# A change to a kernel

A Trainium2 kernel in raw Bass. Each change is traced through the code before it is run; then its result is given, and at the end why.

## The inputs

From the reference program:

~~~python
D_MODEL = 1024
BATCH = 1
SEQ = 256
DEPTH = 2
GRID_W = 64
CTX_LEN = 256
HEAD_DIM = 64
N_Q_HEADS = 8
N_KV_HEADS = 2
ATTN_WIDTH = N_Q_HEADS * HEAD_DIM
KV_WIDTH = 2 * N_KV_HEADS * HEAD_DIM
CONV_CH = D_MODEL - ATTN_WIDTH
CONF_K = 31
ROPE_AXIS_DIM = HEAD_DIM // 2
ROPE_THETA = 10000.0
Q_BLOCK = 128
EVEN_IN = ATTN_WIDTH + KV_WIDTH + 2 * CONV_CH
SC_K = 3
N_EXPERTS = 16
EC_CAPACITY = 2
EXPERT_FF = 1024
N_MOD = 6
EPS = 1e-6
N_EVEN = (DEPTH + 1) // 2
N_ODD = DEPTH // 2
DEPTH_2 = 1
CHUNK = 64
MEM_LEN = 256
MIX_WIDTH = D_MODEL
FOX_WIDTH = MIX_WIDTH // 2
FOX_HEAD_DIM = 64
FOX_HEADS = FOX_WIDTH // FOX_HEAD_DIM
GLA_WIDTH = MIX_WIDTH - FOX_WIDTH
GLA_HEADS = 4
GLA_VALUE_DIM = GLA_WIDTH // GLA_HEADS
GLA_KEY_DIM = GLA_VALUE_DIM // 2
GLA_KEY_WIDTH = GLA_HEADS * GLA_KEY_DIM
GLA_GATE_RANK = 16
GLA_TAU = 16.0
XATTN_HEADS = 4
XATTN_HEAD_DIM = D_MODEL // XATTN_HEADS
D_FF = 4 * D_MODEL
IN_WIDTH = sum(IN_SIZES)
_drawn_inputs = setup_inputs
def setup_inputs(seed=0):
    out = dict(first_inputs(seed))
    for name, value in second_inputs(seed + 1).items():
        if name != "x":
            out[name + "_2"] = value
    return out
def setup_inputs(seed=0):
    import zlib
    import numpy as np
    out = dict(_drawn_inputs(seed))
    spreads = {}
    factors = {'ev_q_g': 8.0,
     'ev_k_g': 8.0,
     'ev_conv_b': 6.248,
     'ev_ln_b': 8.0,
     'norm_mix_g_2': 3.071,
     'fox_b_f_2': 16.399,
     'fox_q_norm_g_2': 8.0,
     'fox_k_norm_g_2': 8.0,
     'gla_b_gate_2': 8.0,
     'gla_out_norm_g_2': 7.753,
     'norm_xattn_g_2': 8.0,
     'norm_mem_g_2': 8.0,
     'xattn_q_norm_g_2': 8.0,
     'xattn_k_norm_g_2': 8.0,
     'norm_mlp_g_2': 11.577}
    for name, (base, spread) in spreads.items():
        noise = np.random.default_rng([zlib.crc32(name.encode()), seed]).standard_normal(out[name].shape)
        drawn = base * np.exp(spread * noise) if base else spread * noise
        out[name] = jnp.asarray(drawn.astype(out[name].dtype))
    for name, factor in factors.items():
        out[name] = (out[name] * factor).astype(out[name].dtype)
    return out
~~~

## The kernel

This version passes the check below. Parts that the changes do not touch are left out, as marked.

~~~python
import numpy as np
import concourse.bass as bass
from concourse import mybir
from contextlib import ExitStack
F32 = mybir.dt.float32
I32 = mybir.dt.int32
F32R = mybir.dt.float32r
ACT = mybir.ActivationFunctionType
ALU = mybir.AluOpType
AX = mybir.AxisListType
P = 128
D = 1024
N = 256
NT = N // P
KD = D // P
EPS = 1e-6
HD = 64
NQ, NKV = 8, 2
AW = NQ * HD
CONVK = 31
CT = 4
PADW = N + CONVK - 1
# ... lines 23 to 36 left out
TRANSPOSED = [n for n in NORMS if n != "final"]
# ... lines 38 to 43 left out
    half = np.float32(32)
# ... lines 45 to 65 left out
FIRST = {}
_n = 0
for _name, _k in STREAM:
    FIRST[_name] = _n
# ... lines 70 to 85 left out
def build(nc, a):
    ctx = ExitStack()
    with ctx:
# ... lines 89 to 95 left out
        def sem(name):
            if name not in sems:
                sems[name] = ctx.enter_context(nc.semaphore(name))
            return sems[name]
# ... lines 100 to 102 left out
        xT_t = sb("xT", [P, KD * N])
# ... lines 104 to 113 left out
        mhalf = sb("mhalf", [P, NT])
        sil = sb("silu_c", [P, KD, 32])
        ones = sb("ones", [P, N])
        lnrow = sb("ln_row", [P, N])
        sm = sb("small", [P, 256])
        scr = sb("scratch", [P, 10496])
        ps = ctx.enter_context(nc.psum_tensor("ps", [P, 8, 512], F32))
# ... lines 121 to 126 left out
        xT = xT_t[:, :].rearrange("p (k n) -> p k n", k=KD)
        ident = cst[:, C_ID:C_ID + P]
        scan_mask = cst[:, C_SCAN:C_SCAN + N]
        def at(off, **dims):
            n = 1
            for v in dims.values():
                n *= v
            v = scr[:, off:off + n]
            if len(dims) == 1:
                return v
            names = " ".join(dims)
            return v.rearrange(f"p ({names}) -> p {names}", **dims)
# ... lines 139 to 141 left out
        qk = at(5632, t=NT, h=12, e=HD)
        vall = at(7168, t=4, e=128)
        gpad = at(7680, c=CT, n=PADW)
        sg = cacc = at(8824, c=CT, n=N)
        csq = at(5632, c=CT, n=N)
        cw = at(9848, c=CT, j=34)
        cwrow = at(8824, d=512)
        grow = at(9336, i=P)
        crow = at(9464, i=P)
        grow2 = gate_bc[0:2 * STEPS, 0:P * RUN]
        ada_b = at(9984, i=512)
        sq = rows_t[:, 0:1280].rearrange("p (t h e) -> p t h e", t=NT, h=10)
        sq_ctx = rows_t[:, 1280:1536].rearrange("p (t h e) -> p t h e", t=NT, h=2)
# ... lines 155 to 200 left out
        lf2 = lnrow[:, :]
# ... lines 202 to 209 left out
        memT = xT
# ... lines 211 to 247 left out
        def arrived(eng, i):
            eng.wait_ge(sem(f"slot{slot_of(i)}_loaded"), 16 * loads_until(i))
# ... lines 250 to 259 left out
        def whole(eng, name, j=0):
            used_up(eng, FIRST[name] + j)
        def slot8(i):
            return ring[:, slot_of(i), :].rearrange("p (k n) -> p k n", k=KD)
# ... lines 264 to 273 left out
        def flat(v):
            return v.rearrange("p a b -> p (a b)")
# ... lines 276 to 286 left out
        NORM_BANKS = {n: (4, 5, 6, 7) for n in TRANSPOSED}
# ... lines 288 to 306 left out
        FINAL_G = 6 + SCK
        GAINS = (7 + SCK) * KD
        NORM2 = 7 + SCK
# ... lines 310 to 317 stand in the diff
        MLP = [("up", 0)]
        for j in range(8):
            MLP += [("up", j + 1)] * (j < 7) + [("down", j)]
# ... lines 321 to 353 left out
        def low(eng, ops, i, only=(0, 1)):
# ... lines 355 to 361 left out
        def _(sp):
# ... lines 363 to 366 left out
            def columns(name, w, count, width=512, col0=0):
                v = w.rearrange("(k p) n -> p k n", k=KD)
                for j in range(count):
                    i, c = FIRST[name] + j, col0 + width * j
                    load(i, slot8(i)[:, :, 0:width], v[:, :, c:c + width])
# ... lines 372 to 376 left out
            def experts(loop):
                l, g0, g1, base = loop
                weights = [a[f"moe_w_{name}"][l] for name in ("gate", "up", "down")]
# ... lines 380 to 428 left out
            sp.dma_start(slot8(i)[:, :, 0:8], v[:, :, 1536:1544]).then_inc(sem("forget_cols"), 16)
            sp.dma_start(slot8(i)[:, :, 32:48], v[:, :, 2568:2584]).then_inc(sem(f"slot{slot_of(i)}_loaded"), 16)
# ... lines 431 to 447 left out
        def _(act):
# ... lines 449 to 463 left out
            def transposed(name, dst):
                v, bank, (scale, shift) = TRANSPOSED.index(name), NORM_BANKS[name], affine(name)
                if name in MODS:
                    act.wait_ge(sem("mod_cols"), MODS[name])
                for b in (1, 3):
                    act.wait_ge(sem("norm_T"), 4 * v + b + 1)
                    for k in (2 * b, 2 * b + 1):
                        src = ps[:, bank[b], 256 * (k % 2):256 * (k % 2) + 256]
# ... lines 472 to 478 left out
            def high(i, only=(0, 1)):
                arrived(act, i)
# ... lines 481 to 487 left out
            def norm_high(name, dst):
                v, bank, scale = TRANSPOSED.index(name), NORM_BANKS[name], affine(name)[0]
                for b in range(4):
                    act.wait_ge(sem("norm_T"), 4 * v + b + 1)
                    for k in (2 * b, 2 * b + 1):
                        last = nc.scalar.activation(dst[:, k, :], ps[:, bank[b], 256 * (k % 2):256 * (k % 2) + 256], ACT.Copy,
                                                    scale=scale[:, k:k + 1])
                    last.then_inc(sem("x_high"), 1)
            def columns_high(first, banks, dst):
                for b, bank in enumerate(banks):
                    act.wait_ge(sem("cols_ps"), first + b + 1)
                    nc.scalar.activation(flat(dst[:, 2 * b:2 * b + 2, :]), pb(bank), ACT.Copy).then_inc(sem("x_high"), 1)
            act.wait_ge(sem("x_in"), 16)
            squares("x", h, xT_rows)
            transposed("x", xT)
            act.dma_start(cwrow[0:CONVK, :], a["ev_conv_w"][0]).then_inc(sem("params_in"), 16)
            for j, n in enumerate(("ev_conv_b", "ev_ln_g", "ev_ln_b")):
                act.dma_start(cwrow[CONVK + j:CONVK + j + 1, :], a[n]).then_inc(sem("params_in"), 16)
            for j, n in enumerate(("ev_q_g", "ev_k_g")):
                act.dma_start(qkg[:, j, :], a[n][0].partition_broadcast(P)).then_inc(sem("params_in"), 16)
            act.dma_start(cst[:, C_FOX:], a["cst"][:, C_FOX:]).then_inc(sem("params_in"), 16)
            act.wait_ge(sem("ctx_in"), 16)
            squares("ctx", ctx_rows, by_token(flat(cT)))
# ... lines 511 to 518 stand in the diff
                nc.scalar.activation(qk[:, t, 0:NQ, :].rearrange("p (i w) e -> p w i e", w=2),
                                     pb(t).rearrange("p (w i e) -> p w i e", w=2, e=HD), ACT.Copy)\
                    .then_inc(sem("ev_rows"), 1)
            transposed("ctx", cT)
            for w, bank in ((0, 2), (1, 3)):
# ... lines 524 to 530 stand in the diff
                                         src[:, 0:128].rearrange("p (h e) -> p h e", e=HD), ACT.Copy)\
                        .then_inc(sem("ev_rows"), 1)
                    nc.scalar.activation(vall[:, 2 - 2 * w + t, :], src[:, 128:256], ACT.Copy).then_inc(sem("ev_rows"), 1)
                if not w:
                    act.wait_ge(sem("inverses"), 1)
                    nc.scalar.activation(sm[:, 24:44], sm[:, 24:44], ACT.Sqrt).then_inc(sem("roots"), 1)
            act.wait_ge(sem("inverses"), 2)
            nc.scalar.activation(sm[:, 44:48], sm[:, 44:48], ACT.Sqrt).then_inc(sem("roots"), 1)
            act.wait_ge(sem("ev_qkT_ps"), 1)
            for b in range(2):
                nc.scalar.activation(flat(qT[:, 2 * b:2 * b + 2, :]), pb(b), ACT.Copy).then_inc(sem("ev_qT"), 1)
            def ev_probs_T(m):
# ... lines 543 to 545 left out
                nc.scalar.activation(flat(pT[:, 1]), pb(5), ACT.Copy).then_inc(sem("ev_pT_act"), 1)
            for n in range(NT * NQ):
                act.wait_ge(sem("ev_max"), n + 1)
                if n >= 2:
                    act.wait_ge(sem("ev_pT_ps"), n - 1)
                nc.scalar.activation(pexp[:, n % 2, :], pb(n % 3), ACT.Exp, bias=sm[:, 64 + n:65 + n],
# ... lines 552 to 563 stand in the diff
                arrived(act, FIRST["ev_out"] + j)
                if j and p == 0:
                    act.wait_ge(sem("half_used"), 1)
                elif j:
                    whole(act, "ev_out", 0)
# ... lines 569 to 571 left out
            for c in range(CT):
                nc.scalar.activation(cacc[:, c, :], cacc[:, c, :], ACT.Silu, scale=cw[:, c, 32:33],
                                     bias=cw[:, c, 33:34]).then_inc(sem("cv_out"), 1)
            for b in range(2):
                c = slice(2 * b, 2 * b + 2)
                act.wait_ge(sem("cv_out"), 2 * b + 2)
                nc.scalar.activation(ev_x[0][0][:, c, :], cacc[:, c, :], ACT.Copy).then_inc(sem("x_high"), 1)
            for b in range(2):
                act.wait_ge(sem("ev_aT_ps"), b + 1)
                nc.scalar.activation(flat(ev_x[1][0][:, 2 * b:2 * b + 2, :]), pb(4 + b), ACT.Copy).then_inc(sem("x_high"), 1)
            act.wait_ge(sem("ev_pv"), NT * NQ)
# ... lines 583 to 585 left out
            def route(l):
                name = f"moe{l}"
                squares(name, h, route_junk[l], "h_ready", 4 * l + 3)
                transposed(name, xT)
# ... lines 590 to 593 left out
            def experts(loop):
                l, g0, g1, base = loop
                scale, shift = affine(f"moe{l}")
                with act.Fori(g0, g1) as g:
# ... lines 598 to 613 left out
                    nc.scalar.activation(flat(hT[:, 4:8, :]), pb(7), ACT.Copy).then_inc(sem("mo_hT_act"), 1)
# ... lines 615 to 622 left out
            def key_columns(j):
                act.wait_ge(sem("cols_ps"), 2 * j + 2)
                nc.scalar.activation(flat(memkT[:, 4 * j + 2:4 * j + 4, :]), pb(5 + 2 * j), ACT.Copy).then_inc(sem("cols"), 1)
            for j in range(2):
                if j:
                    key_columns(0)
                whole(act, ("wk", "wk_rest")[j])
# ... lines 630 to 669 left out
            for c in range(0, KD, 2):
                nc.scalar.activation(sc_hi[:, c:c + 2, :], xT[:, c:c + 2, :], ACT.Copy).then_inc(sem("x_high"), 1)
# ... lines 672 to 693 left out
            nc.scalar.activation(small_hi[1], slot8(N0)[:, 5:8, 0:48], ACT.Copy).then_inc(sem("w_high"), 1)
# ... lines 695 to 727 left out
            act.wait_ge(sem("inverses"), 4)
            nc.scalar.activation(sm[:, 32:64], sm[:, 32:64], ACT.Sqrt).then_inc(sem("roots"), 1)
            def scaled_rows(name, dst, banks, func=ACT.Copy):
                whole(act, name)
                for t in range(NT):
                    nc.scalar.activation(dst[:, t, :], pb(banks[t]), func, scale=row_scale[:, t:t + 1]).then_inc(sem("values"), 1)
            scaled_rows("w_gv", gv, (4, 5))
            high(FIRST["w_fv"])
            for w in range(2):
                act.wait_ge(sem("cols_ps"), 4 + 2 * w + 2)
                nc.scalar.activation(flat(fT[:, w, 2:4, :]), pb(FT[w][1]), ACT.Copy).then_inc(sem("cols"), 1)
# ... lines 739 to 815 left out
            for j in range(8):
# ... lines 817 to 819 left out
                for b in range(2):
                    last = nc.scalar.activation(flat(uT[:, j % 2, 2 * b:2 * b + 2, :]), pb(4 + 2 * (j % 2) + b), ACT.Relu)
# ... lines 822 to 829 left out
        def _(pool):
# ... lines 831 to 833 left out
            link(nc.gpsimd.memset(mhalf[:, :], -0.5))
            nc.gpsimd.memset(ones[:, :], 1.0).then_inc(sem("cleared"), 1)
            def store_gate(g):
                pool.wait_ge(sem("ada_rows"), g + 1)
                l, s = g // 3, g % 3 - 1
                for j in range(2):
                    r = 32 * (2 * s + j)
                    pool.dma_start(gate_dram[l, s:s + 1, 512 * j:512 * (j + 1)], flat(mrow[r:r + 1, g % 3]))\
                        .then_inc(sem(GATE_OUT[g]), 16)
# ... lines 843 to 845 left out
            def rms(name):
                u = NORMS.index(name)
                for t in range(NT):
                    c = slice(t, t + 1)
                    pool.wait_ge(sem("norm_ss"), 2 * u + t + 1)
                    link(nc.gpsimd.tensor_scalar(ms[:, u, c], ss[:, u, c], 1.0 / D, EPS, ALU.mult, ALU.add))
                    nc.gpsimd.tensor_tensor(rstd[:, u, c], ms[:, u, c], mhalf[:, c], ALU.pow).then_inc(sem("norm_rstd"), 1)
            rms("x")
# ... lines 854 to 860 stand in the diff
            for g in (4, 5):
                gates_stored(pool, g)
            load_gate(0, 1)
# ... lines 864 to 869 left out
            link(nc.gpsimd.tensor_scalar(ms[:, u, :], ms[:, u, :], XD * EPS, None, ALU.mult))
            for j in range(2):
                v = sm[:, 4 * j:4 * j + 4].rearrange("p (t w) -> p t w", t=NT)
                pool.wait_ge(sem("xk_ss"), 4 * j + 4)
                link(nc.gpsimd.tensor_tensor(v, v, ms[:, u, :].unsqueeze(2).broadcast_to([P, NT, 2]), ALU.add))
                link(nc.gpsimd.tensor_scalar(sm[:, 4 * j:4 * j + 4], sm[:, 4 * j:4 * j + 4], 1.0 / XD, None, ALU.mult))
                nc.gpsimd.tensor_tensor(sm[:, 32 + 4 * j:36 + 4 * j], sm[:, 4 * j:4 * j + 4], mhalf[:, 0:1].broadcast_to([P, 4]),
                                        ALU.pow).then_inc(sem("head_rstd"), 1)
# ... lines 878 to 913 left out
            pool.dma_start(flat(NB), nb_dram.rearrange("h n -> (h n)").partition_broadcast(P)).then_inc(sem("forget_sums_io"), 16)
            pool.wait_ge(sem("small2_in"), SMALL2 * 16)
            pool.wait_ge(sem("values"), 4)
            link(nc.gpsimd.tensor_tensor(gr, gr, glag.unsqueeze(1).broadcast_to([P, NT, 512]), ALU.mult))
            mask = cst[:, C_FOX:C_FOX + P].unsqueeze(1).broadcast_to([P, FOXH, P])
            pool.wait_ge(sem("params_in"), PARAMS * 16)
            pool.wait_ge(sem("forget_sums_io"), 32)
            pool.wait_ge(sem("fqk_normed"), 1)
            nc.gpsimd.tensor_tensor(NB0, NB[:, :, 0:P], mask, ALU.add).then_inc(sem("nb_masked"), 1)
# ... lines 923 to 932 left out
            nc.gpsimd.tensor_tensor(NB[:, :, P:N], NB[:, :, P:N], mask, ALU.add).then_inc(sem("nb_masked"), 1)
# ... lines 934 to 955 left out
        def _(dve):
# ... lines 957 to 977 left out
            def norm_low(name, hi):
                v, bank, scale = TRANSPOSED.index(name), NORM_BANKS[name], affine(name)[0]
                for b in range(4):
                    dve.wait_ge(sem("x_high"), 4 * SPLIT_INPUTS.index(name) + b + 1)
                    for k in (2 * b, 2 * b + 1):
                        last = nc.vector.scalar_tensor_tensor(xT_r[:, k, :], ps[:, bank[b], 256 * (k % 2):256 * (k % 2) + 256],
# ... lines 984 to 986 left out
            def columns_low(name, first, banks, lo, hi):
                for b, bank in enumerate(banks):
                    dve.wait_ge(sem("x_high"), 4 * SPLIT_INPUTS.index(name) + first + b + 1)
                    nc.vector.tensor_tensor(flat(lo[:, 2 * b:2 * b + 2, :]), pb(bank), flat(hi[:, 2 * b:2 * b + 2, :]).bitcast(F32),
                                            ALU.subtract).then_inc(sem("x_split"), 1)
            def ada_rows(g, bank):
# ... lines 993 to 997 left out
                nc.vector.tensor_copy(flat(mrow[:, g % 3]), pb(bank)).then_inc(sem("ada_rows"), 1)
            def mod_cols(g, bank):
                dve.wait_ge(sem("mod_T"), g + 1)
                v = pb(bank).rearrange("p (b s j c) -> p s j b c", b=4, s=2, c=32)
# ... lines 1002 to 1005 left out
                def scale(name, s, gain, cond=0):
                    return nc.vector.scalar_tensor_tensor(k_order(acol[:, SCALE[name], :]), v[:, s, :, :, cond], 1.0,
                                                          k_order(gcol[:, gain, :]), ALU.add, ALU.mult)
# ... lines 1009 to 1019 left out
            def tile_whole(n, name, j, t):
                if j == 1 and t == 0:
                    dve.wait_ge(sem("tile_0_whole"), n + 1)
                else:
                    whole(dve, name, j)
            def add_gated(n, name, banks, rows=rows):
                for j in range(2):
                    s = slice(512 * j, 512 * j + 512)
                    for t in range(NT):
                        tile_whole(n, name, j, t)
                        nc.vector.tensor_tensor(rows[:, t, s], pb(banks[2 * j + t]), gate_bc[:, s], ALU.mult)\
                            .then_inc(sem("gate_used"), 1)
                        dve.wait_ge(sem("gate_used"), 4 * n + 2 * j + t + 1)
                        nc.vector.tensor_tensor(h[:, t, s], h[:, t, s], rows[:, t, s], ALU.add).then_inc(sem("h_ready"), 1)
            def add_plain(n, name, banks):
                for j in range(2):
                    for t in range(NT):
                        s = slice(512 * j, 512 * j + 512)
                        tile_whole(n, name, j, t)
                        nc.vector.tensor_tensor(h[:, t, s], h[:, t, s], pb(banks[2 * j + t]), ALU.add)\
                            .then_inc(sem("h_ready"), 1)
            dve.wait_ge(sem("gains_ps"), 1)
            nc.vector.tensor_copy(flat(gcol[:, :, :]), ps[:, 1, 0:GAINS + 2 * KD]).then_inc(sem("gain_cols"), 1)
            for l in range(2):
                nc.vector.tensor_reduce(stack[:, l, :], ident.rearrange("p (j l e) -> p l e j", j=4, l=2)[:, l], AX.X, ALU.add)
            normed("x", h, rows)
            ada_rows(0, 0)
            dve.wait_ge(sem("gain_cols"), 1)
            nc.vector.tensor_tensor(gcol[:, GAIN["mix2"], :], gcol[:, GAIN["mix2"], :], gcol[:, FINAL_G, :], ALU.mult)
# ... lines 1049 to 1068 stand in the diff
                    k, c = taps_left.pop(0)
                    if k:
                        dve.wait_ge(sem("conv"), tap_of[c])
                        ins = nc.vector.scalar_tensor_tensor(cacc[:, c, :], gpad[:, c, k:k + N], cw[:, c, k:k + 1],
                                                             cacc[:, c, :], ALU.mult, ALU.add)
                    else:
                        ins = nc.vector.tensor_scalar(cacc[:, c, :], gpad[:, c, 0:N], cw[:, c, 0:1], cw[:, c, 31:32],
# ... lines 1076 to 1082 stand in the diff
            taps(TAPS_KV)
            def head_norms(ready, h0, h1, squares, s0):
                n = NT * (h1 - h0)
                v = qk[:, :, h0:h1, :]
                dve.wait_ge(sem("ev_rows"), ready)
                link(nc.vector.tensor_tensor(squares, v, v, ALU.mult))
                link(nc.vector.tensor_reduce(sm[:, s0:s0 + n].rearrange("p (t h) -> p t h", t=NT), squares, AX.X, ALU.add))
                link(nc.vector.tensor_scalar(sm[:, s0:s0 + n], sm[:, s0:s0 + n], 1.0 / HD, EPS, ALU.mult, ALU.add))
                nc.vector.reciprocal(sm[:, 24 + s0:24 + s0 + n], sm[:, s0:s0 + n]).then_inc(sem("inverses"), 1)
                dve.wait_ge(sem("roots"), 1 + s0 // 20)
                hr = sm[:, 24 + s0:24 + s0 + n].rearrange("p (t h) -> p t h", t=NT).unsqueeze(3)
                link(nc.vector.tensor_tensor(v, v, hr.broadcast_to([P, NT, h1 - h0, HD]), ALU.mult))
            def head_gains(t, h0, h1, w):
                return nc.vector.tensor_tensor(qk[:, t, h0:h1, :], qk[:, t, h0:h1, :],
                                               qkg[:, w:w + 1, :].broadcast_to([P, h1 - h0, HD]), ALU.mult)
            head_norms(6, 0, 10, sq, 0)
            for t in range(NT):
                link.mark(head_gains(t, 0, NQ, 0))
                link.mark(head_gains(t, NQ, 10, 1))
            link.wait()
            for t in range(NT):
                cos = cst[:, C_COS + 32 * t:C_COS + 32 * t + 32].unsqueeze(1).broadcast_to([P, 10, 32])
                sin = cst[:, C_SIN + 32 * t:C_SIN + 32 * t + 32].unsqueeze(1).broadcast_to([P, 10, 32])
# ... lines 1106 to 1113 left out
                nc.vector.tensor_tensor(x2, rc, rd, ALU.add).then_inc(sem("ev_rope"), 1)
# ... lines 1115 to 1121 left out
            def attn_rows(t):
                dve.wait_ge(sem("ev_pv"), NQ * (t + 1))
                link(nc.vector.reciprocal(sm[:, 112 + 8 * t:120 + 8 * t], sm[:, 96 + 8 * t:104 + 8 * t]))
                for w in range(2):
                    nc.vector.tensor_tensor(attn[:, t, 256 * w:256 * w + 256].rearrange("p (i e) -> p i e", e=HD),
                                            pb(6 + t).rearrange("p (i w e) -> p w i e", w=2, e=HD)[:, w],
                                            sm[:, 112 + 8 * t:120 + 8 * t].rearrange("p (i w) -> p w i", w=2)[:, w]
                                            .unsqueeze(2).broadcast_to([P, 4, HD]), ALU.mult)\
                        .then_inc(sem("ev_attn"), 1)
# ... lines 1131 to 1142 stand in the diff
            for n in range(NT * NQ):
                dve.wait_ge(sem("ev_s"), n + 1)
                nc.vector.tensor_reduce(sm[:, 64 + n:65 + n], pb(n % 3), AX.X, ALU.max, negate=True)\
                    .then_inc(sem("ev_max"), 1)
                if n % 2 == 1:
# ... lines 1148 to 1150 left out
                    nc.vector.tensor_copy(flat(pT[:, 0]), pb(4)).then_inc(sem("ev_pT_dve"), 1)
                if n % 4 == 1 and n > 1:
                    mod_cols(1 + n // 4, 3)
                taps(TAPS_LOOP)
                if n % 4 == 0 and n:
# ... lines 1156 to 1166 stand in the diff
            def ev_low(j, p):
                n, w, lo, hi = ev_half(j, p)
                dve.wait_ge(sem("w_high"), n + 1)
                nc.vector.tensor_tensor(lo, w, hi.bitcast(F32), ALU.subtract).then_inc(sem("w_split"), 1)
            ev_low(0, 0)
            for p in range(2):
                for b in range(2):
                    hi, lo = (flat(v[:, 2 * b:2 * b + 2, :]) for v in ev_x[p])
                    dve.wait_ge(sem("x_high"), 2 * p + b + 1)
                    nc.vector.tensor_tensor(lo, pb(4 + b) if p else flat(cacc[:, 2 * b:2 * b + 2, :]), hi.bitcast(F32),
# ... lines 1177 to 1184 left out
            def route(l):
# ... lines 1186 to 1193 left out
                transposed(name, xT)
# ... lines 1195 to 1198 left out
                for t in range(NT):
                    link.mark(nc.vector.scalar_tensor_tensor(aff[:, t, :], ps[:, 1, E * t:E * (t + 1)], rstd[:, u, t:t + 1],
                                                             router_bias, ALU.mult, ALU.add))
# ... lines 1202 to 1204 left out
                link(nc.vector.reciprocal(sm[:, 134:136], sm[:, 132:134]))
                nc.vector.tensor_tensor(aff, aff, sm[:, 134:136].unsqueeze(2).broadcast_to([P, NT, E]), ALU.mult)\
# ... lines 1207 to 1214 left out
                link(nc.vector.tensor_tensor_scan(rank[0:E, :], ones[0:E, :], smaskE[0:E, :], 0.0, ALU.mult, ALU.add))
# ... lines 1216 to 1219 left out
                link(nc.vector.tensor_copy(flat(rankT), ps[:, 2, 0:NT * E]))
                def lists(t, e0, e1):
                    iota = cst[:, C_IOTA:C_IOTA + CAP].unsqueeze(1).broadcast_to([P, e1 - e0, CAP])
                    return nc.vector.tensor_tensor(onehot[:, t, CAP * e0:CAP * e1].rearrange("p (e c) -> p e c", c=CAP), iota,
                                                   rankT[:, t, e0:e1].unsqueeze(2).broadcast_to([P, e1 - e0, CAP]), ALU.is_equal)
# ... lines 1225 to 1231 left out
                grp = cst[0:E, C_GRP:C_GRP + GROUPS].unsqueeze(2).broadcast_to([E, GROUPS, N])
                for v, src in ((0, rank), (1, affT)):
                    ins = nc.vector.tensor_tensor(RA[0:E, :, v, :], src[0:E, :].unsqueeze(1).broadcast_to([E, GROUPS, N]),
                                                  grp, ALU.mult)
                ins.then_inc(sem("mo_lists"), 1)
            def experts(loop):
                l, g0, g1, base = loop
                scale, shift = affine(f"moe{l}")
                with dve.Fori(g0, g1) as g:
# ... lines 1241 to 1258 left out
                    nc.vector.tensor_copy(flat(hT[:, 0:4, :]), pb(6)).then_inc(sem("mo_hT_dve"), 1)
# ... lines 1260 to 1267 left out
                    for i in range(4):
                        dve.wait_ge(sem("mo_comb"), 4 * n + i + 2)
                        t, s = i // 2, slice(512 * (i % 2), 512 * (i % 2) + 512)
                        nc.vector.tensor_tensor(h[:, t, s], h[:, t, s], pb((6, 7, 4, 5)[i]), ALU.add).then_inc(sem("mo_h"), 1)
# ... lines 1272 to 1278 left out
            def key_columns(j):
                dve.wait_ge(sem("cols_ps"), 2 * j + 1)
                nc.vector.tensor_copy(flat(memkT[:, 4 * j:4 * j + 2, :]), pb(4 + 2 * j)).then_inc(sem("cols"), 1)
# ... lines 1282 to 1394 left out
            nc.vector.scalar_tensor_tensor(flat(ex[:, 0]), flat(glog), -1.0, flat(glog), ALU.mult, ALU.max).then_inc(sem("gate_abs"), 1)
# ... lines 1396 to 1398 left out
            nc.vector.tensor_tensor_scan(lf2r, ones[0:FOXH, :], lfr, 0.0, ALU.mult, ALU.add).then_inc(sem("lf_cum"), 1)
# ... lines 1400 to 1408 left out
            for j, dst in enumerate((gqT, gkT)):
                nc.vector.tensor_tensor(dst, pb(1 + j).rearrange("p (r n) -> p r n", r=2),
                                        scale_bc.unsqueeze(1).broadcast_to([P, 2, N]), ALU.mult).then_inc(sem("gqk"), 1)
# ... lines 1412 to 1439 left out
            nc.vector.reciprocal(sm[:, 32:64], sm[:, 0:32]).then_inc(sem("inverses"), 1)
# ... lines 1441 to 1443 left out
            dve.wait_ge(sem("roots"), 4)
# ... lines 1445 to 1464 left out
            for w in range(2):
                dve.wait_ge(sem("cols_ps"), 4 + 2 * w + 1)
                nc.vector.tensor_copy(flat(fT[:, w, 0:2, :]), pb(FT[w][0])).then_inc(sem("cols"), 1)
# ... lines 1468 to 1510 left out
            for g in range(2):
                b = 2 * g
                dve.wait_ge(sem("cols_ps"), 12 + b + 1)
                nc.vector.tensor_tensor(xqT[:, 2 * b:2 * b + 2, :], pb(XQT[b]).rearrange("p (k n) -> p k n", k=2),
                                        xqg.unsqueeze(2).broadcast_to([P, 2, N]), ALU.mult).then_inc(sem("cols"), 1)
# ... lines 1516 to 1530 left out
                for t in range(NT):
                    r = sm[:, 112 + 4 * g:116 + 4 * g].rearrange("p (h t) -> p t h", t=NT)[:, t]
                    nc.vector.tensor_tensor(rows[:, t, 512 * g:512 * g + 512].rearrange("p (h e) -> p h e", e=XD),
                                            pb(XO[g] + t).rearrange("p (h e) -> p h e", e=XD),
                                            r.unsqueeze(2).broadcast_to([P, 2, XD]), ALU.mult).then_inc(sem("xo"), 1)
# ... lines 1536 to 1553 left out
            for t in range(NT):
                if t == 0:
                    dve.wait_ge(sem("tile_0_whole"), 5)
                else:
                    whole(dve, "mlp", len(MLP) - 1)
                for j in range(2):
                    s = slice(512 * j, 512 * j + 512)
                    nc.vector.scalar_tensor_tensor(h[:, t, s], pb(2 * t + j), ms[:, u, t:t + 1], h[:, t, s], ALU.mult, ALU.add)\
                        .then_inc(sem("h_ready"), 1)
        @block.tensor
        def _(pe):
            mm = nc.tensor.matmul
            def used(ins):
                ins.then_inc(sem("chunks_used"), 1)
            def ada(g, c, bank):
                i = ada_chunk(g, c)
                arrived(pe, i)
                for k in (0, 1, 2)[:3 if c == 1 else 2]:
                    for j in range(4):
                        r = 4 * g + j
                        lhs, rhs = (sil[:, 2 * c + k, :], slot2(i)[:, k, 512 * j:512 * (j + 1)]) if k < 2 else \
                            (ident[:, r:r + 1].broadcast_to([P, 32]), ada_b)
                        last = mm(ps[32 * j:32 * j + 32, bank, :], lhs, rhs, start=(c == k == 0), stop=(c == 3 and k == 1))
                used(last)
            def ada_columns(g, bank):
                pe.wait_ge(sem("ada_rows"), g + 1)
                for b in range(4):
                    src = run_slice(flat(mrow[:, g % 3]), b) if g % 3 else mrow[:, g % 3, b, :]
                    last = nc.tensor.transpose(ps[:, bank, P * b:P * (b + 1)], src, ident)
                last.then_inc(sem("mod_T"), 1)
            def transposes(name, src, ready="norm_rows", first=None, step=1):
                v, bank = TRANSPOSED.index(name), NORM_BANKS[name]
                first = 2 * NORMED.index(name) + 1 if first is None else first
                for t in range(NT):
                    if ready:
                        pe.wait_ge(sem(ready), first + step * t)
                    for k in range(KD):
                        cols = run_slice(src[:, t, :], k) if name in ("moe0", "moe1") else src[:, t, P * k:P * (k + 1)]
                        last = nc.tensor.transpose(ps[:, bank[k // 2], 256 * (k % 2) + P * t:256 * (k % 2) + P * (t + 1)],
# ... lines 1593 to 1595 left out
            def router_shift(l, bank):
                pe.wait_ge(sem("first_params_in"), 6 * 16)
                for k in range(KD):
                    last = mm(ps[:, bank, 0:E], mcol[:, SHIFT[f"moe{l}"], k:k + 1].broadcast_to([P, P]), wr[:, l, k, :],
# ... lines 1600 to 1603 left out
            def to_rows(i, lhs, banks, width=512, col=0):
                for t in range(NT):
                    for k in range(KD):
# ... lines 1607 to 1616 stand in the diff
                for n, (x, y) in enumerate(((0, 1), (1, 0), (0, 0))):
                    last = mm(out, lhs[x], rhs[y], start=start and n == 0, stop=stop and n == 2)
                return last
            def split_block(i, half, t, kk, x, bank, order=(0, 1)):
# ... lines 1621 to 1623 left out
                return split_product(pb(bank), (x[0][:, k, s], x[1][:, k, s]), (hi[:, c], lo[:, c]),
                                     half == order[0] and kk == 0, half == order[1] and kk == 3)
            def split_half(i, half, x, banks, last_half=False, order=(0, 1), waits=None):
                for t in range(NT):
                    for kk in range(4):
                        if waits and t == 0 and kk % 2 == 0:
                            input_split(waits[0], waits[1] + kk // 2)
                        last = split_block(i, half, t, kk, x, banks[t], order)
# ... lines 1632 to 1634 left out
            def split_rows(i, x, banks, last_chunk=False, waits=None):
                for half in range(2):
                    split_half(i, half, x, banks, last_chunk and half == 1, waits=waits and (waits, 2 * half)).then_inc(sem("w_halves_used"), 1)
            def split_columns(i, x, banks, waits=None):
                for half, (n, w, lo, hi) in enumerate(halves(i)):
                    pe.wait_ge(sem("w_split"), SC_SPLITS + n + 2)
                    for c in range(2):
                        s = slice(P * c, P * (c + 1))
                        for k in range(KD):
                            if waits and half == c == k % 2 == 0:
                                input_split(waits, k // 2)
                            last = split_product(ps[:, banks[half], N * c:N * (c + 1)], (hi[:, k, s], lo[:, k, s]),
# ... lines 1647 to 1650 left out
            def row_transposes(src, banks, ks=range(KD)):
                for k in ks:
                    for t in range(NT):
                        last = nc.tensor.transpose(ps[:, banks[k // 2], N * (k % 2) + P * t:N * (k % 2) + P * (t + 1)],
# ... lines 1655 to 1676 left out
            def kv_rows(bank, lhs):
                i = FIRST["ev_kv"]
                for t in range(NT):
                    for k in range(KD):
# ... lines 1681 to 1696 stand in the diff
            pe.wait_ge(sem("gpad"), 2)
            pe.wait_ge(sem("cv_gate"), 2)
# ... lines 1699 to 1705 stand in the diff
            for c in range(4):
                ada(1, c, 3)
            pe.wait_ge(sem("ev_rope"), 4)
# ... lines 1709 to 1722 left out
            def ev_scores(n):
# ... lines 1724 to 1726 left out
                mm(pb(n % 3), qT[64 * w:64 * w + 64, i, P * t:P * (t + 1)], kT[64 * w:64 * w + 64, :],
# ... lines 1728 to 1735 left out
            def ev_values(n):
                t, i, w = n // 8, n % 8 // 2, n % 2
                pe.wait_ge(sem(("ev_pT_dve", "ev_pT_act")[w]), n // 2 + 1)
                for s in range(4):
                    last = mm(ps[:, 6 + t, 64 * (n % 8):64 * (n % 8) + 64], pT[:, w, s, :], vall[:, s, 64 * w:64 * w + 64],
                              start=(s == 0), stop=(s == 3))
                last.then_inc(sem("ev_pv"), 1)
            def cv_sums(n):
# ... lines 1744 to 1754 stand in the diff
            ev_scores(1)
            for n in range(NT * NQ):
# ... lines 1757 to 1768 stand in the diff
                    ada(2 + n // 4, c, 3)
            ev_values(NT * NQ - 1)
            pe.wait_ge(sem("ev_attn"), 4)
# ... lines 1772 to 1779 left out
            pe.wait_ge(sem("ev_p"), NT * NQ)
            router_shift(0, 2)
            ada_columns(5, 3)
            pe.wait_ge(sem("ev_p"), NT * NQ)
            pe.wait_ge(sem("roots"), 3)
            for j in range(2):
                for p in range(2):
# ... lines 1787 to 1798 left out
                    if p:
                        used(last)
                    else:
                        last.then_inc(sem("half_used"), 1)
            def route(l):
# ... lines 1804 to 1806 left out
                for k in range(KD):
                    j = k % 4
                    last = mm(ps[32 * j:32 * j + 32, 0, 0:N], lf[:, E * (k + 7 * l):E * (k + 7 * l) + 32], xT[:, k, :],
# ... lines 1810 to 1812 left out
                for t in range(NT):
                    last = mm(ps[:, 1, E * t:E * (t + 1)], parts[:, P * t:P * (t + 1)], stack[:, l, :], start=True, stop=True)
# ... lines 1815 to 2251 left out
~~~

## The check

Each version is built for the chip and then run in the instruction-level simulator with its race detector on. The run must end, and the outputs must be finite and agree with the reference within bounds. A version can fail by a data race, a semaphore race, a deadlock, NaN or inf, wrong values, a read of memory that it has not written, or a refusal by the build. The simulator fills memory that was never written with NaN and refuses most reads of bytes that still belong to an earlier tile.

## Change 1, to the kernel above

~~~diff
--- before.py
+++ after.py
@@ -310,8 +310,8 @@
         cw1 = gcol[:, 6:6 + SCK, :].rearrange("p j c -> p c j")
         PARAMS = 7
         SMALL2 = 9
-        LN_AT = 10
-        TAPS_Q, TAPS_KV, TAPS_LOOP = 35, 12, 8
+        TAPS_FIRST, TAPS_Q, TAPS_KV, TAPS_LOOP = 40, 30, 14, 8
+        MEAN_AT, CENTER_AT, SQUARE_AT, VAR_AT, SCALE_AT = 5, 8, 9, 10, 12
         GO = (WO[0], FS)
         GATHER = (6, 7, 2, 3)
         OUT_BLOCKS_AT = (0, 1, 2, 3, 4, 6, 8, 9, 11, 12, 13, 14)
@@ -511,8 +511,11 @@
             for l in range(2):
                 act.dma_start(wr[:, l].rearrange("p (k j) e -> p k j e", j=RUN), a["moe_w_r"][l].rearrange("(k p j) e -> p k j e", p=P, j=RUN)).then_inc(sem("first_params_in"), 16)
             act.dma_start(glam[:, :], a["cst_i"]).then_inc(sem("first_params_in"), 16)
-            whole(act, "ev_gate")
             for j in range(2):
+                if j:
+                    whole(act, "ev_gate")
+                else:
+                    act.wait_ge(sem("ev_part"), 2)
                 nc.scalar.activation(flat(sg[:, 2 * j:2 * j + 2, :]), pb(6 + j), ACT.Sigmoid).then_inc(sem("cv_gate"), 1)
             whole(act, "ev_q")
             for t in range(NT):
@@ -524,7 +527,7 @@
                 if w:
                     whole(act, "ev_kv")
                 else:
-                    act.wait_ge(sem("own_kv"), 1)
+                    act.wait_ge(sem("ev_part"), 3)
                 for t in range(NT):
                     src = ps[:, bank, 256 * t:256 * t + 256]
                     nc.scalar.activation(qk[:, t, 8 + 2 * w:10 + 2 * w, :],
@@ -552,12 +555,9 @@
                                      accum_out=sm[:, 96 + n:97 + n]).then_inc(sem("ev_p"), 1)
                 if n % 2 == 0 and n >= 2:
                     ev_probs_T(n - 1)
-                if n == LN_AT:
+                if n == SQUARE_AT:
                     act.wait_ge(sem("cv_centered"), 1)
                     nc.scalar.activation(flat(csq), flat(cacc), ACT.Square).then_inc(sem("cv_sq"), 1)
-                if n == LN_AT + 1:
-                    act.wait_ge(sem("inverses"), 3)
-                    nc.scalar.activation(lnrow[:, :], lnrow[:, :], ACT.Sqrt).then_inc(sem("roots"), 1)
             ev_probs_T(NT * NQ - 1)
             def ev_high(j, p):
                 n, w, lo, hi = ev_half(j, p)
@@ -854,7 +854,11 @@
             rms("ctx")
             store_gate(1)
             load_gate(0, 0)
-            for g in (2, 4, 5):
+            store_gate(2)
+            pool.wait_ge(sem("inverses"), 3)
+            nc.gpsimd.tensor_tensor(lnrow[:, :], lnrow[:, :], mhalf[:, 0:1].broadcast_to([P, N]), ALU.pow)\
+                .then_inc(sem("roots"), 1)
+            for g in (4, 5):
                 store_gate(g)
             rms("moe0")
             pool.wait_ge(sem("gate_used"), 4)
@@ -1049,20 +1053,21 @@
             mod_cols(0, 0)
             transposed("x", xT)
             normed("ctx", ctx_rows, ctx_rows)
-            dve.wait_ge(sem("cw_ps"), 1)
-            nc.vector.tensor_copy(flat(cw), ps[:, 2, 0:CT * 34]).then_inc(sem("cw"), 1)
             dve.wait_ge(sem("params_in"), PARAMS * 16)
             link.mark(nc.vector.tensor_scalar(qkg[:, 0, :], qkg[:, 0, :], float(HD) ** -0.5, None, ALU.mult))
             edge = CONVK // 2
             link.mark(nc.vector.memset(gpad[:, :, 0:edge], 0.0))
             link(nc.vector.memset(gpad[:, :, edge + N:PADW], 0.0))
-            whole(dve, "ev_u")
-            for j in range(2):
+            def gated(j):
+                if j:
+                    whole(dve, "ev_u")
+                else:
+                    dve.wait_ge(sem("ev_part"), 1)
                 dve.wait_ge(sem("cv_gate"), j + 1)
                 nc.vector.tensor_tensor(gpad[:, 2 * j:2 * j + 2, edge:edge + N],
                                         pb(4 + j).rearrange("p (c n) -> p c n", c=2), sg[:, 2 * j:2 * j + 2, :], ALU.mult)\
                     .then_inc(sem("gpad"), 1)
-            taps_left = [(k, c) for k in range(CONVK) for c in range(CT)]
+            taps_left = [(k, 2 * j + c) for j in range(2) for k in range(CONVK) for c in range(2)]
             TAPS, tap_of = len(taps_left), {}
             def taps(n):
                 for _ in range(min(n, len(taps_left))):
@@ -1076,7 +1081,13 @@
                                                       ALU.mult, ALU.add)
                     ins.then_inc(sem("conv"), 1)
                     tap_of[c] = TAPS - len(taps_left)
+            gated(0)
+            dve.wait_ge(sem("cw_ps"), 1)
+            nc.vector.tensor_copy(flat(cw), ps[:, 2, 0:CT * 34]).then_inc(sem("cw"), 1)
             dve.wait_ge(sem("cw"), 1)
+            dve.wait_ge(sem("gpad"), 1)
+            taps(TAPS_FIRST)
+            gated(1)
             dve.wait_ge(sem("gpad"), 2)
             taps(TAPS_Q)
             transposed("ctx", cT)
@@ -1131,12 +1142,12 @@
             mu = lnrow[:, :].unsqueeze(1).broadcast_to([P, CT, N])
             def ln_center():
                 dve.wait_ge(sem("cv_sum"), 1)
-                link(nc.vector.tensor_scalar(lnrow[:, :], ps[:, 6, 0:N], 1.0 / 512, None, ALU.mult))
+                link(nc.vector.tensor_scalar(lnrow[:, :], ps[:, 7, 0:N], 1.0 / 512, None, ALU.mult))
                 nc.vector.tensor_tensor(cacc, cacc, mu, ALU.subtract).then_inc(sem("cv_centered"), 1)
-            def ln_inverse():
+            def ln_var():
                 dve.wait_ge(sem("cv_sum"), 2)
-                link(nc.vector.tensor_scalar(lnrow[:, :], ps[:, 6, N:2 * N], 1.0 / 512, EPS, ALU.mult, ALU.add))
-                nc.vector.reciprocal(lnrow[:, :], lnrow[:, :]).then_inc(sem("inverses"), 1)
+                nc.vector.tensor_scalar(lnrow[:, :], ps[:, 6, N:2 * N], 1.0 / 512, EPS, ALU.mult, ALU.add)\
+                    .then_inc(sem("inverses"), 1)
             def ln_scale():
                 dve.wait_ge(sem("roots"), 3)
                 nc.vector.tensor_tensor(cacc, cacc, mu, ALU.mult).then_inc(sem("cv_norm"), 1)
@@ -1156,11 +1167,11 @@
                     ada_rows(1 + n // 4, 3)
                 if n == NQ + 1:
                     attn_rows(0)
-                if n == LN_AT:
+                if n == CENTER_AT:
                     ln_center()
-                if n == LN_AT + 1:
-                    ln_inverse()
-                if n == LN_AT + 2:
+                if n == VAR_AT + 2:
+                    ln_var()
+                if n == SCALE_AT + 2:
                     ln_scale()
             ada_rows(5, 3)
             attn_rows(1)
@@ -1607,10 +1618,10 @@
                         last = mm(ps[:, banks[t], col:col + width], lhs[:, k, P * t:P * (t + 1)], slot8(i)[:, k, 0:width],
                                   start=(k == 0), stop=(k == KD - 1))
                 return last
-            def to_columns(i, rhs, banks):
-                for c in range(4):
+            def two_columns(i, half, rhs, bank):
+                for c in range(2 * half, 2 * half + 2):
                     for k in range(KD):
-                        last = mm(ps[:, banks[c // 2], N * (c % 2):N * (c % 2 + 1)], slot8(i)[:, k, P * c:P * (c + 1)],
+                        last = mm(ps[:, bank, N * (c % 2):N * (c % 2 + 1)], slot8(i)[:, k, P * c:P * (c + 1)],
                                   rhs[:, k, :], start=(k == 0), stop=(k == KD - 1))
                 return last
             def split_product(out, lhs, rhs, start, stop):
@@ -1681,16 +1692,17 @@
                         last = mm(ps[:, bank, 256 * t:256 * t + 256], lhs[:, k, P * t:P * (t + 1)], slot8(i)[:, k, 0:256],
                                   start=(k == 0), stop=(k == KD - 1))
                 return last
-            i = FIRST["ev_u"]
-            arrived(pe, i)
-            used(to_columns(i, xT, (4, 5)))
+            u, gate = FIRST["ev_u"], FIRST["ev_gate"]
+            arrived(pe, u)
+            two_columns(u, 0, xT, 4).then_inc(sem("ev_part"), 1)
+            arrived(pe, gate)
+            two_columns(gate, 0, xT, 6).then_inc(sem("ev_part"), 1)
             pe.wait_ge(sem("params_in"), PARAMS * 16)
             for c in range(CT):
                 last = nc.tensor.transpose(ps[:, 2, 34 * c:34 * c + 34], cwrow[0:34, P * c:P * (c + 1)], ident[0:34, 0:34])
             last.then_inc(sem("cw_ps"), 1)
-            i = FIRST["ev_gate"]
-            arrived(pe, i)
-            used(to_columns(i, xT, (6, 7)))
+            used(two_columns(u, 1, xT, 5))
+            used(two_columns(gate, 1, xT, 7))
             i = FIRST["ev_q"]
             arrived(pe, i)
             used(to_rows(i, xT, (0, 1)))
@@ -1699,7 +1711,7 @@
             transposes("ctx", ctx_rows)
             arrived(pe, FIRST["ev_kv"])
             pe.wait_ge(sem("cw"), 1)
-            kv_rows(2, xT).then_inc(sem("own_kv"), 1)
+            kv_rows(2, xT).then_inc(sem("ev_part"), 1)
             normed_columns("ctx")
             used(kv_rows(3, cT))
             pe.wait_ge(sem("ev_rows"), 10)
@@ -1744,11 +1756,12 @@
                 if n == 0:
                     pe.wait_ge(sem("conv"), CT * CONVK)
                     pe.wait_ge(sem("cleared"), 3)
+                    pe.wait_ge(sem("cv_gate"), 2)
+                else:
                     pe.wait_ge(sem("ev_attn"), 2)
-                else:
                     pe.wait_ge(sem("cv_sq"), 1)
                 for c in range(CT):
-                    last = mm(ps[:, 6, N * n:N * (n + 1)], ones[:, 0:P], (cacc, csq)[n][:, c, :],
+                    last = mm(ps[:, 7 - n, N * n:N * (n + 1)], ones[:, 0:P], (cacc, csq)[n][:, c, :],
                               start=(c == 0), stop=(c == CT - 1))
                 last.then_inc(sem("cv_sum"), 1)
             ev_scores(0)
@@ -1757,12 +1770,16 @@
                 if n + 2 < NT * NQ:
                     ev_scores(n + 2)
                 ev_transposed(n)
+                if n == NQ + 1:
+                    pe.wait_ge(sem("cv_centered"), 1)
                 if n:
                     ev_values(n - 1)
                 if n % 4 == 0 and n:
                     ada_columns(1 + n // 4, 3)
-                if n in (LN_AT, LN_AT + 1):
-                    cv_sums(n - LN_AT)
+                if n == MEAN_AT:
+                    cv_sums(0)
+                if n == VAR_AT:
+                    cv_sums(1)
                 if n % 4 == 1:
                     pe.wait_ge(sem("mod_cols"), 2 + n // 4)
                 for c in ((), (0,), (1,), (2, 3))[n % 4]:
~~~

### Trace

1. The hunks, in order.
 - Constants: `LN_AT` goes; `TAPS_FIRST, TAPS_Q, TAPS_KV, TAPS_LOOP = 40, 30, 14, 8` and five `*_AT` indices arrive.
 - ACT: the sigmoid into `sg` for j=0 waits on `ev_part` 2 instead of `whole(act, "ev_gate")`. `own_kv` becomes `ev_part` 3. The Sqrt of `lnrow` goes; the Square moves to n=9.
 - Pool: a pow on `lnrow` waits `inverses` 3 and raises `roots`.
 - DVE: `gated(j)` per half of `gpad`; the `cw` copy moves after `gated(0)`; taps go channel pair by channel pair; the mean is read from bank 7; `ln_var` replaces `ln_inverse`.
 - PE: `two_columns` fills banks 4, 6, then the `cwrow` transposes into bank 2, then banks 5, 7. `cv_sums(0)` goes to bank 7 at n=5 and `cv_sums(1)` to bank 6 at n=10, with a `cv_centered` wait at n=9.

2. `ev_part` counts. The increments are: u half 0 (1), gate half 0 (2), `kv_rows(2, xT)` (3), all on PE matmuls, which complete in program order by the Trainium skill's page on TensorE. DVE waits 1, ACT waits 2 and 3. No other printed increment exists, so each value names one event.

3. Chunk counting. `used` still fires for u first and gate second, as before. `arrived(pe, gate)` now comes before `used` of u, so two ring slots must be held at once. The slot count is left out. `whole(dve, "ev_u")` for j=1 follows the matmuls into bank 5, and `whole(act, "ev_gate")` those into bank 7.

4. What does the j=0 sigmoid overwrite? `sg = cacc = at(8824, c=CT, n=N)` covers scratch columns 8824 to 9848. For j=0, `sg[:, 0:2, :]` covers 8824 to 9336 on all 128 partitions. `cwrow = at(8824, d=512)` covers exactly 8824 to 9336, on partitions 0 to 33: the convolution taps, bias and layer-norm rows that ACT's DMAs bring in.

5. Who reads `cwrow`, and when? PE does: `nc.tensor.transpose(ps[:, 2, 34 * c:34 * c + 34], cwrow[0:34, P * c:P * (c + 1)], ...)` for c=0..3, after `pe.wait_ge(sem("params_in"), PARAMS * 16)`. In the new order PE runs u half 0, gate half 0 (`ev_part` becomes 2), then that wait, then the four transposes.
 ACT's sigmoid j=0 needs only `act.wait_ge(sem("ev_part"), 2)`, which is raised by the matmul just before the transposes.
 Formerly `whole(act, "ev_gate")` was met only after all gate matmuls, and those were issued after the transposes, so the old wait also ordered the `cwrow` read. That duty went with the removed line.

6. Does another line restore the order? Between the `first_params_in` DMAs and the sigmoid, the diff shows the ACT code: `for j in range(2)`, the new wait, the activation. There is no `cw_ps` wait there. Could an earlier ACT wait do it? `cw_ps` is raised by the last transpose, which PE issues after the matmul that raises `ev_part` to 2, so an earlier ACT wait implying it would have to wait on something later in PE's queue. No printed ACT line does so. The DVE wait on `cw_ps` sits after `gated(0)`, which itself waits `cv_gate` 1, raised by this very sigmoid; it orders nothing for ACT.

7. The DMA side. The five DMAs writing `cwrow` and `qkg`, plus others, raise `params_in`; four of them write `cwrow`. PE waits for 7*16 only after `ev_part` reaches 2. No printed ACT line waits on `params_in` before the sigmoid. Issue on ACT's own queue is not completion, so a DMA write to `cwrow` is also unordered with the sigmoid's write. The left-out ACT lines 449 to 463 could contain some wait inside a helper, but the PE transposes remain unordered regardless.

8. Timing gives no cover either. With `ev_part` at 2, ACT may start the sigmoid while PE is waiting on `params_in` or transposing. Should the write win, `cw` holds sigmoids instead of taps. The pair write by ACT and read by PE overlaps on every schedule in addresses and has no edge between them, so the detector has something to report whichever side runs first.

9. The second half: `sg[:, 2:4]` is 9336 to 9848, where `grow` and `crow` lie. Its sigmoid keeps `whole(act, "ev_gate")`, later than the transposes.

10. Taps. The new list has 62 entries for channels 0 and 1, then 62 for 2 and 3. `taps(40)` after `gpad` 1 stays in the first pair. Its k=0 trips write `cacc[:, 0]` and `cacc[:, 1]`, over `sg[:, 0:2]`, already read by `gated(0)` whose completion is awaited as `gpad` 1. `gated(1)` then precedes `taps(30)`, which reaches 70 and enters channel 2 at entry 62, after `gpad` 2. Then 14 makes 84, leaving 40: five loop trips of 8, n=0..4. PE's wait `conv` 124 at n=5 needs DVE trip 4 only, whose scores are issued by PE trip 2.

11. Bank 7 for the mean. `cv_sums(0)` at PE n=5 writes `ps[:, 7, 0:N]` after `cv_gate` 2, so ACT's sigmoid read of bank 7 is over. `ev_values` writes bank 6 for indices 0 to 7 and bank 7 from index 8, that is at n=9, where PE waits `cv_centered` first. DVE raises that at n=8, needing `ev_s` 9, issued at PE n=6. No cycle there.

12. Bank 6 for the variance: PE n=10 waits `ev_attn` 2, from `attn_rows(0)` at DVE n=9, which needs `ev_pv` 8, met by PE n=8. The Square at ACT n=9 needs `cv_centered` from DVE n=8. `ln_var` comes at n=12, the pool pow follows, and `ln_scale` waits `roots` 3 at n=14. DVE has met `roots` 2 before `inverses` reaches 3, so the third increment is unambiguous. Both pow operands are SBUF, so Pool may take them. Pool's `store_gate(2)` needs `ada_rows` 3, raised at DVE n=4, ahead of `ln_var`; this closes.

13. Weighing. The one fault is the early sigmoid over `cwrow`: ACT's write of scratch 8824 to 9336 against PE's transposes, and against the DMA landing, with no ordering semaphore. It is certain by structure and met before the attention loop. Wrong taps would be a consequence, but the detector should name the unordered accesses first. The forecast is a data race.

Verdict before the run: it fails with a data race (chance of passing: 4 in 100).

### Result

The version failed with a data race.

~~~text
RaceCondition: Single-core race (core 0)
WRITE(scratch) without proper synchronization with prior op WRITE(scratch) that updates params_in to 16, but this WRITE only waited on params_in >= 0. The prior op is SDMA packets on HWDGE queue of Activation (qActDynamicHW) engines 0 (#3 on engine 0).
Prior Instruction I-627 : ACT DMACopy out=[dt.float32@scratch_set+8824:[[10496, 31], [1, 512]]] in=[dt.float32@in_ev_conv_w_set:[[512, 31], [1, 512]]] queue=qActDynamicHW mode=Copy oob_is_err=True cce_op=AluOpType.bypass single_packet=False ant_dge_precooked=True  update:S[params_in]+=16
Current Instruction I-641 : ACT Activation wait:S[ev_part]>=2 out=[dt.float32@scratch_set+8824:[[10496, 128], [1, 512]]] in=[dt.float32@ps_set+3072:[[4096, 128], [1, 512]], 0, 1, 0] func=ActivationFunctionType.Sigmoid  update:S[cv_gate]++1
~~~

## Trying a fix

Steps 4 to 7 found this fault. I-641 is the j=0 sigmoid, waiting only for `ev_part` 2; I-627 is the `ev_conv_w` DMA into `cwrow` at 8824, raising `params_in` to 16. The sigmoid needs `cw_ps`, which follows both the DMAs and the PE reads.

~~~diff
--- before.py
+++ after.py
@@ -517,4 +517,5 @@
                 else:
                     act.wait_ge(sem("ev_part"), 2)
+                    act.wait_ge(sem("cw_ps"), 1)
                 nc.scalar.activation(flat(sg[:, 2 * j:2 * j + 2, :]), pb(6 + j), ACT.Sigmoid).then_inc(sem("cv_gate"), 1)
             whole(act, "ev_q")
~~~

PE raises `cw_ps` after waiting for all seven `params_in` DMAs and transposing `cwrow`, so one wait orders the sigmoid behind the landings and the reads. ACT issues those DMAs earlier, and PE needs nothing from the sigmoid before the transposes, so no cycle arises. The half split stays. The remaining risk is a hidden fault in ring slots held by u and gate, or in the moved sums and the Pool pow; their printed counts close. Chance of passing: 86 in 100.

The patched version passed the check.

The run confirms that the added wait removes the reported race and that nothing the check reports lay behind it; the patched version was not run on a chip. The patch cures the fault, since `cw_ps` covers the landings and the PE reads. It gives up the first sigmoid's overlap with the `params_in` wait and the transposes. Issuing the transposes before the gate's first `two_columns` is another place to mend. That the ring can hold u and gate at once rests on the runs, since the slot count is left out.

## Why change 1 failed

The rule: an engine's write to bytes that a DMA writes or another engine reads needs an ordering, here a wait, and a DMA issued from ACT, as here, is ordered against such a write by a completion semaphore, not by its issuing queue. The code, the message and the Trainium skill's DMA page agree on it.

Before the change, `whole(act, "ev_gate")` followed gate matmuls queued on PE behind both its `params_in` wait and the transposes, so it protected these bytes.

The race is real on a chip as well: a late DMA could overwrite gate values, or PE could transpose sigmoids as taps (not run).

The trace in hindsight. Steps 4 to 7 decided it. The message names the DMA write against the sigmoid. The PE read that the trace put first is a second unordered pair on the same bytes, not named by the message, and the same wait orders it.

Step 7 is false in "The five DMAs writing `cwrow` and `qkg`": four write `cwrow` and two write `qkg`, six in all, and the `cst` load makes the seven of `PARAMS`.

Step 3 rested on the left-out slot count, and step 7 noted the left-out ACT lines. The patched version, which differs only in one added wait, passed. For the simulator that settles the two slots held, the tap order, the move of the mean to bank 7 and the pow on Pool, though no run tested any of them alone.

To carry over. When a wait is replaced by an earlier one on a split product, list what the old wait also implied through the producer's queue, including DMA landings and reads of any buffer that aliases the bytes now written sooner.
